# A change to a kernel

A Trainium2 kernel in raw Bass. Each change is traced through the code before it is run; then its result is given, and at the end why.

## The inputs

From the reference program:

~~~python
D_MODEL = 1024
BATCH = 1
SEQ = 512
DEPTH = 1
GRID_W = 64
CTX_LEN = 256
N_MOD = 6
NORM_EPS = 1e-6
FOURIER_GROUPS = 4
FOURIER_GROUP_DIM = 64
FOURIER_WIDTH = FOURIER_GROUPS * FOURIER_GROUP_DIM
DIFF_HEADS = 6
DIFF_HEAD_DIM = 64
DIFF_VALUE_DIM = 2 * DIFF_HEAD_DIM
DIFF_QK_WIDTH = DIFF_HEADS * 2 * DIFF_HEAD_DIM
DIFF_V_WIDTH = DIFF_HEADS * DIFF_VALUE_DIM
IN_WIDTH = FOURIER_WIDTH + 2 * DIFF_QK_WIDTH + DIFF_V_WIDTH
MIX_WIDTH = FOURIER_WIDTH + DIFF_V_WIDTH
QUERY_BLOCK = 128
ROPE_BASE = 10000.0
ROPE_AXIS_DIM = DIFF_HEAD_DIM // 2
N_EXPERTS = 64
TOP_K = 8
N_EXPERT_GROUPS = 8
TOP_K_GROUPS = 4
D_EXPERT = 256
ROUTED_SCALE = 2.5
EXPERT_BLOCK = 128
kernel_name = "hybrid_fourier_diffattn_moe_dit"
_drawn_inputs = setup_inputs
def setup_inputs(seed: int = 0) -> dict:
    key = jax.random.key(seed)
    ks = jax.random.split(key, 26)
    def nrm(k, shape, scale):
        return jax.random.normal(k, shape, jnp.float32) * scale
    def gain(k, shape):
        return 1.0 + 0.1 * jax.random.normal(k, shape, jnp.float32)
    d = D_MODEL
    return {
        "x": nrm(ks[0], (BATCH, SEQ, d), 1.0),
        "c": nrm(ks[1], (BATCH, d), 1.0),
        "ctx": nrm(ks[2], (BATCH, CTX_LEN, d), 1.0),
        "c_ctx": nrm(ks[3], (d,), 1.0),
        "w_mod": nrm(ks[4], (DEPTH, d, N_MOD * d), d ** -0.5),
        "b_mod": nrm(ks[5], (DEPTH, N_MOD * d), 0.02),
        "g_attn_pre": gain(ks[6], (DEPTH, d)),
        "g_attn_post": gain(ks[7], (DEPTH, d)),
        "w_in": nrm(ks[8], (DEPTH, d, IN_WIDTH), d ** -0.5),
        "w_fourier": nrm(ks[9], (DEPTH, FOURIER_GROUPS, FOURIER_GROUP_DIM, FOURIER_GROUP_DIM), FOURIER_GROUP_DIM ** -0.5),
        "lambda_q1": nrm(ks[10], (DEPTH, DIFF_HEAD_DIM), 0.1),
        "lambda_k1": nrm(ks[11], (DEPTH, DIFF_HEAD_DIM), 0.1),
        "lambda_q2": nrm(ks[12], (DEPTH, DIFF_HEAD_DIM), 0.1),
        "lambda_k2": nrm(ks[13], (DEPTH, DIFF_HEAD_DIM), 0.1),
        "g_subln": gain(ks[14], (DEPTH, DIFF_VALUE_DIM)),
        "w_out": nrm(ks[15], (DEPTH, MIX_WIDTH, d), MIX_WIDTH ** -0.5),
        "g_ffn_pre": gain(ks[16], (DEPTH, d)),
        "g_ffn_post": gain(ks[17], (DEPTH, d)),
        "w_router": nrm(ks[18], (DEPTH, d, N_EXPERTS), d ** -0.5),
        "router_bias": nrm(ks[19], (DEPTH, N_EXPERTS), 0.01),
        "w_gate": nrm(ks[20], (DEPTH, N_EXPERTS, d, D_EXPERT), d ** -0.5),
        "w_up": nrm(ks[21], (DEPTH, N_EXPERTS, d, D_EXPERT), d ** -0.5),
        "w_down": nrm(ks[22], (DEPTH, N_EXPERTS, D_EXPERT, d), D_EXPERT ** -0.5),
        "ws_gate": nrm(ks[23], (DEPTH, d, D_EXPERT), d ** -0.5),
        "ws_up": nrm(ks[24], (DEPTH, d, D_EXPERT), d ** -0.5),
        "ws_down": nrm(ks[25], (DEPTH, D_EXPERT, d), D_EXPERT ** -0.5),
    }
def setup_inputs(seed=0):
    import zlib
    import numpy as np
    out = dict(_drawn_inputs(seed))
    spreads = {}
    factors = {}
    for name, (base, spread) in spreads.items():
        noise = np.random.default_rng([zlib.crc32(name.encode()), seed]).standard_normal(out[name].shape)
        drawn = base * np.exp(spread * noise) if base else spread * noise
        out[name] = jnp.asarray(drawn.astype(out[name].dtype))
    for name, factor in factors.items():
        out[name] = (out[name] * factor).astype(out[name].dtype)
    return out
~~~

## The kernel

This version passes the check below. Parts that the changes do not touch are left out, as marked.

~~~python
import math
from contextlib import ExitStack
import concourse.bass as bass
from concourse import mybir
F32 = mybir.dt.float32
I32 = mybir.dt.int32
U32 = mybir.dt.uint32
ALU = mybir.AluOpType
ACT = mybir.ActivationFunctionType
AX = mybir.AxisListType.X
P = 128
D = 1024
KC = D // P
NLAT, NCTX = 512, 256
NT = NLAT // P
NCT = NCTX // P
NTOK = NLAT + NCTX
FW = 256
HEADS, HD = 6, 64
VD = 2 * HD
QKW = HEADS * VD
NE, TOPK, NGRP, TOPG = 64, 8, 8, 4
GE = NE // NGRP
DE = 256
MIXC = (FW + QKW) // P
EPS = 1e-6
LAM0 = 0.8 - 0.6 * math.exp(-0.3 * 0)
ROUTED_SCALE = 2.5
UNITS = HEADS * NT
U = 4
MAXOV = NLAT * TOPK // P - 1
# ... lines 32 to 37 stand in the diff
WBUF = 3 * GU_W
FRONT = 8 * 512
NFRONT = 5
RBUFS = 6
C_ID, C_TRI, C_IOTA, C_LT, C_V, C_CC, C_SC = 0, 128, 256, 448, 512, 544, 672
C_MAP = 800
C_ROW = 802
C_ALL = 803
def at(index, size):
    return slice(index, index + size) if isinstance(index, int) else bass.ds(index, size)
def need(eng, sem, value):
    if not (isinstance(value, int) and value <= 0):
        eng.wait_ge(sem, value)
def build(nc, A):
    ctx = ExitStack()
    sb = lambda name, shape, dt=F32: ctx.enter_context(nc.sbuf_tensor(name, shape, dt))
    sem = lambda name: ctx.enter_context(nc.semaphore(name))
    with ctx:
        xres = sb("xres", [P, NT, D])
        heap = sb("heap", [P, 2 * WBUF + NFRONT * FRONT])
# ... lines 58 to 60 left out
        freg = sb("freg", [P, 2560])
        grow = sb("grow", [P, 2, D])
        const = sb("const", [P, C_ALL])
# ... lines 64 to 75 left out
        wrt = sb("wrt", [P, KC, NE])
        rbias = sb("rbias", [P, NE])
        take = sb("take", [P, U], I32)
        put = sb("put", [P, U, 4], I32)
        ps = ctx.enter_context(nc.psum_tensor("ps", [P, 8, 512], F32))
        psf = ps[:].rearrange("p b n -> p (b n)")
        h2_dram = nc.dram_tensor("h2_rows", [NLAT, D], F32, kind="Internal").ap()
        y_dram = nc.dram_tensor("y_rows", [NLAT * TOPK, D], F32, kind="Internal").ap()
        hT = hreg[:].rearrange("p (c n) -> p c n", c=KC)
        mixT = hreg[:, 0:MIXC * NLAT]
        mixTv = mixT.rearrange("p (c n) -> p c n", c=MIXC)
        fg = hreg[:, 4096:6144].rearrange("p (t j s n) -> p t j s n", t=NT, j=2, s=2)
        hT2 = hreg[:, 0:KC * NLAT].rearrange("p (c n) -> p c n", c=KC)
        xg = hreg[:, 4096:6144].rearrange("p (s n) -> p s n", s=2)
        qreg = heap[:, 0:2 * WBUF]
        xn = qreg[:, 0:6144].rearrange("p (t n) -> p t n", t=NCT + NT)
        qT = qreg[:, 0:3072]
        kT = qreg[:, 3072:7680]
        vt = qreg[:, 7680:12288].rearrange("p (t n) -> p t n", t=NCT + NT)
        tmp1 = qreg[:, 6144:7168]
        h2 = qreg[:, 7168:9216].rearrange("p (s n) -> p s n", s=2)
        shy = qreg[:, 0:4096].rearrange("p (t n) -> p t n", t=NT)
# ... lines 98 to 104 stand in the diff
        ropeA = sreg[:, 0:1024].rearrange("p (s n) -> p s n", s=2)
        ropeB = sreg[:, 1024:2048].rearrange("p (s n) -> p s n", s=2)
        srow = sreg[:, 0:2048].rearrange("p (s n) -> p s n", s=2)
        xgT = sreg[:, 0:2048].rearrange("p (s c n) -> p s c n", s=2, c=KC)
        hmid = sreg[:, 2048:2560].rearrange("p (s n) -> p s n", s=2)
        smid = grow[:, 0].rearrange("p (t n) -> p t n", t=NT)
        hmT = sreg[:, 2560:3072].rearrange("p (s c n) -> p s c n", s=2, c=2)
        lamv = sreg[:, 2048:2304].rearrange("p (i d) -> p i d", i=4)
        wbd = sreg[:, 2304:2560].rearrange("p (j n) -> p j n", j=2)
        bd = sreg[:, 2560:3072].rearrange("p (j s n) -> p j s n", j=2, s=2)
        ropet = freg[:, 1024:1536].rearrange("p (t s d) -> p t s d", t=NT, s=2)
        qz = freg[:, 0:512].rearrange("p (s m n) -> p s m n", s=2, m=2)
        onrm = freg[:, 512:768].rearrange("p (s n) -> p s n", s=2)
        junk = freg[:, 768:896]
        silc = grow[:, 1, 0:256].rearrange("p (c s) -> p c s", c=KC)
        osb = grow[:, 1, 256:512].rearrange("p (s n) -> p s n", s=2)
        FT = freg[:, 0:1024].rearrange("p (j n) -> p j n", j=2)
        aT = freg[:, 1024:2560].rearrange("p (s n) -> p s n", s=2)
        sq = freg[:, 1024:2048]
        yb = freg[:, 0:2048].rearrange("p (s n) -> p s n", s=2)
        scT = freg[:, 0:256]
        gsil = freg[:, 2048:2560].rearrange("p (s n) -> p s n", s=2)
        ident = const[:, C_ID:C_ID + P]
        tri = const[:, C_TRI:C_TRI + P]
        iota = const[:, C_IOTA:C_IOTA + NB]
        cond_in, const_in, small_in, late_in = sem("cond_in"), sem("const_in"), sem("small_in"), sem("late_in")
        wbd_zero, wbd_in = sem("wbd_zero"), sem("wbd_in")
        x_in = [sem(f"x_in{t}") for t in range(NCT + NT)]
        item_in = [sem(f"item_in{s}") for s in range(NFRONT)]
        dve_step, pool_step = sem("dve_step"), sem("pool_step")
        setup = sem("setup")
        silc_ready, lam_sum, lam_exp = sem("silc_ready"), sem("lam_sum"), sem("lam_exp")
        squares, rms_ready, xn_ready = sem("squares"), sem("rms_ready"), sem("xn_ready")
        bd_done, bd_ready = sem("bd_done"), sem("bd_ready")
        mod_done, mod_ready = sem("mod_done"), sem("mod_ready")
        tlat_done, tctx_done = sem("tlat_done"), sem("tctx_done")
        hlat_raw, hctx_raw = sem("hlat_raw"), sem("hctx_raw")
        hlat_ready, hctx_ready = sem("hlat_ready"), sem("hctx_ready")
        proj_done, roped, rope_sum, copied = sem("proj_done"), sem("roped"), sem("rope_sum"), sem("copied")
        turn_done, turn_out = sem("turn_done"), sem("turn_out")
        g_done, g_ready, fmix_done, fmix_ready = sem("g_done"), sem("g_ready"), sem("fmix_done"), sem("fmix_ready")
        q_staged = sem("q_staged")
        s_done = [sem("s_done0"), sem("s_done1")]
        nmax = [sem("nmax0"), sem("nmax1")]
        exped = [sem("exped0"), sem("exped1")]
        combined, at_done = sem("combined"), sem("at_done")
        at_out = [sem("at_out_act"), sem("at_out_dve")]
        pv_done, o_copied, o_square, o_rms, o_normed = sem("pv_done"), sem("o_copied"), sem("o_square"), sem("o_rms"), sem("o_normed")
        ot_done, ot_out = sem("ot_done"), sem("ot_out")
        rowc_ready, row_done = sem("rowc_ready"), sem("row_done")
        row_out = [sem("row_out_act"), sem("row_out_dve")]
        pool_tick = sem("pool_tick")
        wo_done, y_square, y_rms, y_scaled, x1_ready = (sem(n) for n in ("wo_done", "y_square", "y_rms", "y_scaled", "x1_ready"))
        x1_square, x1_rms, h_scaled, h2_ready = (sem(n) for n in ("x1_square", "x1_rms", "h_scaled", "h2_ready"))
        h2_stored = [sem("h2_stored0"), sem("h2_stored1")]
        h2t_done, h2t_act, h2t_dve = sem("h2t_done"), sem("h2t_act"), sem("h2t_dve")
# ... lines 161 to 167 stand in the diff
        shd_in = sem("shd_in")
        w_in = [sem(f"w_in{s}") for s in range(U)]
        d_in = [sem(f"d_in{s}") for s in range(U)]
        take_ready, put_ready = sem("take_ready"), sem("put_ready")
        xg_in = [sem("xg_in0"), sem("xg_in1")]
        gu_done, gate_ready, mid_ready = sem("gu_done"), sem("gate_ready"), sem("mid_ready")
        mt_done, mt_out = sem("mt_done"), sem("mt_out")
        xt_done, xt_act, xt_dve = sem("xt_done"), sem("xt_act"), sem("xt_dve")
        dn_done, y_act, y_dve = sem("dn_done"), sem("y_act"), sem("y_dve")
        y_out = [sem("y_out0"), sem("y_out1")]
        moe_done = sem("moe_done")
        r_in = [sem(f"r_in{c}") for c in range(2 * NT)]
        r_red, r_sum, r_square, r_rms, r_scaled, r_gated, stored = (
            sem(n) for n in ("r_red", "r_sum", "r_square", "r_rms", "r_scaled", "r_gated", "stored"))
        r_fin = [sem("r_fin_pool"), sem("r_fin_dve")]
        CHUNK_TILES = [range(2, 6), range(2, 6), range(6), range(6), range(6)]
        proj_units = [(c, t) for c in range(5) for t in CHUNK_TILES[c]]
        chunk_end = [max(i for i, (c, _) in enumerate(proj_units) if c == k) + 1 for k in range(5)]
# ... lines 186 to 191 left out
        place = {name: i for i, (name, _, _) in enumerate(items)}
# ... lines 193 to 215 left out
                return [(v[:, 0], A["ws_gate"][0].rearrange("(p c) n -> p (c n)", c=KC)),
                        (v[:, 1], A["ws_up"][0].rearrange("(p c) n -> p (c n)", c=KC))]
            raise KeyError(name)
        def landed_shared(eng):
            i = place["shgu"]
            eng.wait_ge(item_in[i % NFRONT], 16 * (i // NFRONT + 2))
        shd = ring[:, 3 * WBUF:3 * WBUF + GU_W]
        def wbuf(s):
            k = 1 + (s + 2) % U
            return heap[:, k * WBUF:(k + 1) * WBUF]
        def gate_up(buf):
            return buf[:, 0:2 * GU_W].rearrange("p (w c n) -> p w c n", w=2, c=KC)
        def down(buf):
            return buf[:, 2 * GU_W:].rearrange("p (c n) -> p c n", c=2)
        def done_scatters(g, u):
            k = (u - 3) // 2 + 1 if (u - 1) % 2 == 0 else (u - 4) // 2 + 1
            return g * (32 * U // 2) + 32 * k
# ... lines 233 to 238 stand in the diff
        def halves(bank):
            return ps[:, bank].rearrange("p (a w n) -> p a w n", a=2, w=2)
        def hot(t):
# ... lines 242 to 248 stand in the diff
            n_rope = n_copy = n_turn = 0
            unit_free = []
            for i, (c, t) in enumerate(proj_units):
                bank, tok = i % 4, t * P
                rope = t >= NCT and c < 4
                width = (512, 512, 512, 256, 0)[c]
                slot = n_turn % 2
                if rope:
                    n_rope += 1
                    unit_free.append((roped, n_rope))
                    def dve_step_(e, i=i, c=c, t=t, bank=bank, width=width, slot=slot, n=n_turn):
                        e.wait_ge(proj_done, i + 1)
                        if n >= 2:
                            e.wait_ge(turn_done, n - 1)
                        lo = FW if c == 0 else 0
                        g = (width - lo) // HD
                        src = ps[:, bank, lo:width]
# ... lines 266 to 268 left out
                        e.tensor_tensor(a.rearrange("p (g d) -> p g d", d=HD), src.rearrange("p (g d) -> p g d", d=HD),
                                        cs, ALU.mult)
# ... lines 271 to 276 left out
                        for x in range(2):
                            snx = sn[:, x].unsqueeze(1).broadcast_to([P, g, 2, 16])
                            for half in range(2):
                                snh = sn[:, x, half].unsqueeze(1).broadcast_to([P, g, 16])
                                last = e.tensor_tensor(bv[:, :, x, half], sv[:, :, x, 1 - half], snh, ALU.mult)
# ... lines 282 to 333 left out
        def _(sp):
# ... lines 335 to 337 left out
            sp.dma_start(const[:], A["consts"]).then_inc(const_in, 16)
# ... lines 339 to 344 left out
            for i, (name, _, _) in enumerate(items):
                if i >= NFRONT:
                    _, used, count = items[i - NFRONT]
# ... lines 348 to 358 left out
            def next_expert(g, u):
                code = [sp.value_load(steer[0:1, at(u * (NB // U) + g - i, 1)], min_val=0,
                                      max_val=2 * (NE // U) - 1) for i in range(2)]
                return code[0] >> 1, code[1] >> 1
            def expert(number, u):
                return bass.ds(number.with_bounds(min_val=1, max_val=NE // U - 1) * U + u, 1)
            def load_gate_up(g, u):
                now, before = next_expert(g, u)
                sp.wait_ge(gu_done, g * U + (u - U + 1))
                with sp.If(now > before):
# ... lines 369 to 373 left out
            def load_down(g, u):
                now, before = next_expert(g, u)
                sp.wait_ge(dn_done, g * U + (u - U + 1))
                with sp.If(now > before):
# ... lines 378 to 389 left out
            turns = sp.value_load(steer[0:1, NB:NB + 1], min_val=0, max_val=TURNS - 1) + 1
            with sp.Fori(0, SPANS) as q:
                with sp.If(q * SPAN + 1 < turns):
                    with sp.Fori(1, SPAN + 1) as i:
                        g = (q * SPAN + i).with_bounds(min_val=1, max_val=TURNS - 1)
                        with sp.If(g < turns):
# ... lines 396 to 401 left out
            yv = y_dram.rearrange("(t p k) (h n) -> t h p k n", p=P, k=TOPK, h=2)
# ... lines 403 to 414 left out
        def _(act):
            col = lambda a: a.rearrange("(p c) -> p c", c=KC)
            small = [(bmod[:], A["b_mod"][0].rearrange("(m p c) -> p m c", m=6, c=KC)),
# ... lines 418 to 425 left out
            assert len(small) == NSMALL and len(late) == NLATE
            for dst, src in small:
# ... lines 428 to 575 left out
            turns = act.value_load(steer[0:1, NB:NB + 1], min_val=0, max_val=TURNS - 1) + 1
            with act.Fori(0, SPANS) as q:
                with act.If(q * SPAN + 1 < turns):
                    with act.Fori(1, SPAN + 1) as i:
                        g = (q * SPAN + i).with_bounds(min_val=1, max_val=TURNS - 1)
                        with act.If(g < turns):
# ... lines 582 to 595 left out
        def _(pe):
            mm = nc.tensor.matmul
            def modulation(m):
# ... lines 599 to 602 left out
                for k in range(KC):
                    if k == 4:
                        item_landed(pe, f"mod{m}1")
                    for g in range(4):
                        last = mm(ps[32 * g:32 * g + 32, 6 + m % 2, 0:256], silc[:, k],
# ... lines 608 to 630 left out
            def turn(k):
# ... lines 632 to 634 left out
                _, slot, nh, staged = turns[k]
# ... lines 636 to 643 left out
            for i, (c, t) in enumerate(proj_units):
# ... lines 645 to 648 left out
                for k in range(KC):
# ... lines 650 to 653 left out
                    last = mm(ps[:, i % 4], hT[:, k, t * P:(t + 1) * P], w[:, k], start=(k == 0), stop=(k == KC - 1))
                last.then_inc(proj_done, 1)
                if i == 0:
                    pe.wait_ge(wbd_in, 64)
                    for j in range(2):
                        for s in range(2):
                            last = mm(ps[:, 7, (2 * j + s) * P:(2 * j + s + 1) * P],
                                      const[:, (C_CC, C_SC)[s]:(C_CC, C_SC)[s] + P], wbd[:, j], start=True, stop=True)
# ... lines 662 to 666 left out
            pe.wait_ge(roped, sum(1 for s, _ in plan_proj["free"] if s is roped))
            pe.wait_ge(turn_out, n_turn)
            pe.wait_ge(bd_ready, 1)
            for t in range(NT):
                for j in range(2):
                    last = mm(ps[:, t, 256 * j:256 * j + 256], FT[:, j, t * P:(t + 1) * P],
# ... lines 673 to 677 left out
            for j in range(2):
                for t in range(NT):
                    for s in range(2):
                        last = mm(ps[:, 4 + j], fg[:, t, j, s], dft[:, s, t], start=(t == 0 and s == 0),
# ... lines 682 to 685 left out
            def scores(n, h, qt, m):
# ... lines 687 to 689 left out
                mm(ps[:, 2 * m], qz[:, qt % 2, m], kT[:, at(h * NTOK, 512)], start=True, stop=True)
                mm(ps[:, 2 * m + 1, 0:256], qz[:, qt % 2, m], kT[:, at(h * NTOK + 512, 256)],
                   start=True, stop=True).then_inc(s_done[m], 1)
            def values(n, h, qt):
# ... lines 694 to 696 left out
                for k in range(NCT + NT):
                    last = mm(ps[:, 6, 0:VD], aT[:, qt % 2, k * P:(k + 1) * P], vt[:, k, at(h * VD, VD)],
# ... lines 699 to 744 left out
            for i in range(8):
# ... lines 746 to 748 left out
                for c in range(4):
                    last = mm(ps[:, 4 + half, c * P:(c + 1) * P],
# ... lines 751 to 768 left out
            for t in range(NT):
                if t >= 2:
                    pe.wait_ge(y_scaled, t - 1)
                for n in range(2):
                    if t == 0 and n == 1:
                        item_landed(pe, "wo1")
                    for c in range(MIXC):
                        last = mm(ps[:, 2 * (t % 2) + n], mixTv[:, c, t * P:(t + 1) * P], w[n][:, c],
# ... lines 777 to 783 left out
            def shared_gu(t):
# ... lines 785 to 787 left out
                for k in range(KC):
                    last = mm(ps[:, t % 2], hT2[:, k, t * P:(t + 1) * P], gu[:, :, k], start=(k == 0), stop=(k == KC - 1))
                last.then_inc(sgu_done, 1)
            def shared_down(t):
# ... lines 792 to 802 left out
                for n in range(2):
                    for c in range(2):
                        last = mm(ps[:, 2 + n], hmT[:, t % 2, c], dn[:, c, n * 512:(n + 1) * 512],
# ... lines 806 to 812 left out
            for k in range(KC):
                for h in range(2):
                    last = mm(ps[NE * h:NE * h + NE, 7, 0:256], wrt[:, k], hT2[:, k, 256 * h:256 * h + 256],
                              start=(k == 0), stop=(k == KC - 1))
            last.then_inc(logits_done, 1)
            pe.wait_ge(scores_ready, 1)
            for j in range(2):
                last = nc.tensor.transpose(ps[:, 7, 256 + P * j:256 + P * j + P], scT[:, P * j:P * j + P], ident)
            last.then_inc(scores_turned, 1)
            shared_gu(1)
            pe.wait_ge(mask_ready, 1)
            mask = rt[:, 256:512].rearrange("p (t e) -> p t e", t=NT)
            for t in range(NT):
                mm(ps[:, 4, t * NE:(t + 1) * NE], tri, mask[:, t], start=True, stop=(t == 0))
                for s in range(t):
                    mm(ps[:, 4, t * NE:(t + 1) * NE], ones[:], mask[:, s], start=False, stop=(s == t - 1))
            for t in range(NT):
                last = mm(ps[:, 5, 0:NE], ones[:], mask[:, t], start=(t == 0), stop=(t == NT - 1))
# ... lines 831 to 844 stand in the diff
            for a in range(2):
                for n in range(2):
                    mm(ps[64 * n:64 * n + 64, 4 + a, 0:2 * NB], ident[:, 64 * a:64 * a + 64], table,
                       start=True, stop=True)
            mm(ps[0:1, 0, 0:NB], const[:, C_MAP + 1:C_MAP + 2], table[:, 0:NB], start=True, stop=True)
            for u in range(U):
                last = mm(ps[0:1, 0, NB + u * (NB // U):NB + (u + 1) * (NB // U)], freg[:, 224 + u:225 + u],
                          ident[:, 0:NB // U], start=True, stop=True)
            last.then_inc(table_spread, 1)
            def turn_x(n, s, k):
                pe.wait_ge(xg_in[s], 16 * (k + 1))
                for c in range(KC):
                    last = nc.tensor.transpose(ps[:, 4 + c // 4, (c % 4) * P:(c % 4 + 1) * P],
                                               xg[:, s].rearrange("p (j c) -> p j c", c=KC)[:, :, c], ident)
                last.then_inc(xt_done, 1)
            def pe_block(g, u):
                b = g * U + u
                first = isinstance(g, int) and b == 0
                code = pe.value_load(steer[0:1, at(u * (NB // U) + g, 1)], min_val=0, max_val=2 * (NE // U) - 1)
                if not first:
                    before = pe.value_load(steer[0:1, code_before(g, u)], min_val=0, max_val=2 * (NE // U) - 1)
# ... lines 866 to 870 left out
                def gate_up_half(a):
                    for k in range(KC):
                        for f in range(2):
                            last = mm(halves(u % 2)[64 * f:64 * f + 64, a], xgT[:, u % 2, k, 64 * a:64 * a + 64],
                                      gu[:, :, k, P * f:P * f + P], start=(k == 0), stop=(k == KC - 1))
                    return last
                with pe.If((code & 1) > 0):
# ... lines 878 to 884 left out
            def code_before(g, u):
                return at((u - 1) % U * (NB // U) + (g if u else g - 1), 1)
# ... lines 887 to 892 left out
            def down_turn(b, u, code):
# ... lines 894 to 898 left out
                def down_half(a):
                    m = hmT[:, (u - 1) % 2].rearrange("p a (c n) -> p a c n", c=2)
                    for c in range(2):
                        for n in range(2):
                            last = mm(ps[64 * n:64 * n + 64, 2 + a], m[:, a, c], dn[:, c, n * 512:(n + 1) * 512],
                                      start=(c == 0), stop=(c == 1))
                    return last
                with pe.If((code & 1) > 0):
                    down_half(1)
                down_half(0).then_inc(dn_done, 1)
            def pe_ending(g):
                code = pe.value_load(steer[0:1, code_before(g, 0)], min_val=0, max_val=2 * (NE // U) - 1)
# ... lines 911 to 919 left out
            turns = pe.value_load(steer[0:1, NB:NB + 1], min_val=0, max_val=TURNS - 1) + 1
            with pe.Fori(0, SPANS) as q:
                with pe.If(q * SPAN + 1 < turns):
                    with pe.Fori(1, SPAN + 1) as i:
                        g = (q * SPAN + i).with_bounds(min_val=1, max_val=TURNS - 1)
                        with pe.If(g < turns):
# ... lines 926 to 933 left out
        def _(dve):
            steps = [0]
            def link(ins):
                steps[0] += 1
                ins.then_inc(dve_step, 1)
                dve.wait_ge(dve_step, steps[0])
# ... lines 940 to 942 left out
            for t in range(NCT + NT):
# ... lines 944 to 946 left out
                dve.tensor_scalar(xn[:, t], src, nrm[:, 2, t:t + 1], None, ALU.mult).then_inc(xn_ready, 1)
# ... lines 948 to 963 left out
            dve.scalar_tensor_tensor(scl1[:], modc[:, 1], 1.0, gain[:, 0].unsqueeze(2).broadcast_to([P, KC, 2]),
                                     ALU.add, ALU.mult).then_inc(mod_ready, 1)
            dve.wait_ge(mod_ready, 3)
            for c in range(KC):
                dve.wait_ge(hlat_raw, c + 1)
                dve.tensor_scalar(hT[:, c, NCTX:], hT[:, c, NCTX:], scl1[:, c, 0:1], modc[:, 0, c, 0:1],
                                  ALU.mult, ALU.add).then_inc(hlat_ready, 1)
            dve.wait_ge(late_in, 16 * NLATE)
            for i in range(2):
                last = dve.tensor_tensor_reduce(out=junk[:, i * HD:(i + 1) * HD], in0=lamv[:, 2 * i], in1=lamv[:, 2 * i + 1],
                                                scale=1.0, scalar=0.0, op0=ALU.mult, op1=ALU.add,
# ... lines 975 to 980 left out
            dve.tensor_scalar(gsub[:, 1:2], gsub[:, 0:1], 1.0 - LAM0, None, ALU.mult).then_inc(setup, 1)
# ... lines 982 to 996 left out
            def dve_unit(h, u):
# ... lines 998 to 1000 left out
                for m in range(2):
                    dve.wait_ge(s_done[m], n + 1)
                    dve.tensor_reduce(st[:, m:m + 1], psf[:, 1024 * m:1024 * m + NTOK], AX, ALU.max, negate=True)\
# ... lines 1004 to 1009 left out
                alink(dve.scalar_tensor_tensor(st[:, 6:7], st[:, 2:3], lam[:, 4:5], st[:, 5:6], ALU.mult, ALU.mult), n, 1)
                dve.scalar_tensor_tensor(prob[:, u % 2, 0], prob[:, u % 2, 1], st[:, 6:7], prob[:, u % 2, 0],
                                         ALU.mult, ALU.add).then_inc(combined, 1)
# ... lines 1013 to 1024 left out
            dve.tensor_tensor(rowc[:, 0], modc[:, 2, :, 0], gain[:, 1], ALU.mult)
            dve.scalar_tensor_tensor(rowc[:, 1], modc[:, 4, :, 0], 1.0, gain[:, 2], ALU.add, ALU.mult)
            dve.tensor_copy(rowc[:, 2], modc[:, 3, :, 0])
            dve.tensor_tensor(rowc[:, 3], modc[:, 5, :, 0], gain[:, 3], ALU.mult).then_inc(rowc_ready, 1)
# ... lines 1029 to 1039 left out
            for t in range(NT):
# ... lines 1041 to 1044 left out
                dve.scalar_tensor_tensor(tmp1, psf[:, b * 512:b * 512 + D], nrm[:, 2, 6 + t:7 + t], grow[:, 0],
                                         ALU.mult, ALU.mult).then_inc(y_scaled, 1)
# ... lines 1047 to 1052 left out
                dve.scalar_tensor_tensor(h2[:, t % 2], xres[:, t], nrm[:, 2, 10 + t:11 + t], srow[:, 0],
                                         ALU.mult, ALU.mult).then_inc(h_scaled, 1)
# ... lines 1055 to 1058 left out
            sc = rt[:, 0:256]
            mask = rt[:, 256:512]
            sel, selm, selr, wn, sslot = (rt[:, 512 + 256 * i:768 + 256 * i] for i in range(5))
# ... lines 1062 to 1067 left out
            ovf = freg[:, 0:512]
            nb, bend, base = (ovf[:, 64 * i:64 * i + 64] for i in range(3))
            small = ovf[:, 192:256]
            ints = freg[:, 256:384].bitcast(I32)
            intl = freg[:, 384:416].bitcast(I32)
            cmp3 = freg[:, 416:480]
# ... lines 1074 to 1076 left out
            dve.wait_ge(scores_turned, 1)
            turned = ps[:, 7, 256:512].rearrange("p (j h e) -> p h j e", j=2, h=2)
            dve.tensor_tensor(sel.rearrange("p (h j e) -> p h j e", h=2, j=2), turned,
                              rbias[:].unsqueeze(1).unsqueeze(1).broadcast_to([P, 2, 2, NE]), ALU.add)
            link(dve.tensor_copy(sc.rearrange("p (h j e) -> p h j e", h=2, j=2), turned))
            for t in range(NT):
                for g in range(NGRP):
                    last = dve.max(out=m8[:, t, g], in_=sel[:, t * NE + g * GE:t * NE + (g + 1) * GE])
# ... lines 1085 to 1090 left out
            link(dve.tensor_tensor(t48(cmp2), other, own, ALU.is_equal))
            earlier = const[:, C_LT:C_LT + 64].unsqueeze(1).broadcast_to([P, NT, 64])
            link(dve.tensor_tensor(t4(cmp2), t4(cmp2), earlier, ALU.mult))
            link(dve.tensor_tensor(cmp1, cmp1, cmp2, ALU.add))
            link(dve.tensor_reduce(rank, cmp1.rearrange("p (g k) -> p g k", k=NGRP), AX, ALU.add))
            link(dve.tensor_scalar(rank, rank, float(TOPG), -1e30, ALU.is_ge, ALU.mult))
            link(dve.tensor_tensor(selm.rearrange("p (g e) -> p g e", e=GE), sel.rearrange("p (g e) -> p g e", e=GE),
                                   rank.unsqueeze(2).broadcast_to([P, NT * NGRP, GE]), ALU.add))
            for t in range(NT):
                last = dve.max(out=v8[:, 8 * t:8 * t + 8], in_=selm[:, t * NE:(t + 1) * NE])
            link(last)
            for t in range(NT):
                dve.max_index(idx[:, 8 * t:8 * t + 8], v8[:, 8 * t:8 * t + 8], selm[:, t * NE:(t + 1) * NE])
            for t in range(NT):
                last = dve.match_replace(selr[:, t * NE:(t + 1) * NE], v8[:, 8 * t:8 * t + 8],
                                         selm[:, t * NE:(t + 1) * NE], -3e38)
# ... lines 1107 to 1110 left out
            link(dve.tensor_tensor(selr, sc, mask, ALU.mult))
            link(dve.tensor_reduce(small[:, 0:4], t4(selr), AX, ALU.add))
            link(dve.tensor_scalar(small[:, 4:8], small[:, 0:4], 1e-20, None, ALU.add))
            link(dve.reciprocal(small[:, 8:12], small[:, 4:8]))
            link(dve.tensor_scalar(small[:, 12:16], small[:, 8:12], ROUTED_SCALE, None, ALU.mult))
            link(dve.tensor_tensor(t4(wn), t4(selr), small[:, 12:16].unsqueeze(2).broadcast_to([P, NT, NE]), ALU.mult))
            pick = scratch[:, 0:NT * TOPK * NE].rearrange("p (i e) -> p i e", e=NE)
            def pick_chosen(table_, out):
                for i in range(NT * TOPK):
                    t = i // TOPK
                    last = dve.scalar_tensor_tensor(pick[:, i], iota[:, 0:NE], idxf[:, i:i + 1],
                                                    table_[:, t * NE:(t + 1) * NE], ALU.is_equal, ALU.mult,
                                                    accum_out=out[:, i:i + 1])
                link(last)
            pick_chosen(wn, wkf)
            dve.wait_ge(pos_done, 1)
            link(dve.tensor_scalar(nb, ps[:, 5, 0:NE], float(P), 1.0, ALU.is_gt, ALU.add))
            link(dve.scalar_tensor_tensor(nb, ps[:, 5, 0:NE], float(2 * P), nb, ALU.is_gt, ALU.add))
            link(dve.scalar_tensor_tensor(nb, ps[:, 5, 0:NE], float(3 * P), nb, ALU.is_gt, ALU.add))
            lane = lambda v, u: v.rearrange("p (j u) -> p u j", u=U)[:, u]
            for u in range(U):
# ... lines 1132 to 1137 stand in the diff
            pick_chosen(sslot, skf)
            link(dve.tensor_copy(ints[:, 0:32], skf))
            dve.tensor_scalar(ints[:, 32:64], ints[:, 0:32], P - 1, None, ALU.bitwise_and)
            dve.tensor_scalar(intl, idx.bitcast(I32), U - 1, None, ALU.bitwise_and)
            dve.tensor_scalar(ints[:, 96:128], ints[:, 0:32], 8, 256 - U, ALU.logical_shift_right, ALU.bitwise_and)
            link(dve.tensor_scalar(ints[:, 64:96], ints[:, 0:32], 5, 7 * U, ALU.logical_shift_right, ALU.bitwise_and))
            link(dve.tensor_tensor(intl, intl, ints[:, 96:128], ALU.bitwise_or))
# ... lines 1145 to 1166 stand in the diff
            link(dve.tensor_copy(steer[:, NB:NB + 3], small[0:1, 40:43]))
            slots_flat = slots.rearrange("p b k -> p (b k)")
# ... lines 1169 to 1175 stand in the diff
            link(dve.tensor_scalar(emp, table[:, 0:NB], 0.0, SKIP, ALU.is_equal, ALU.mult))
            link(dve.scalar_tensor_tensor(rowf, table[:, 0:NB], -1.0, emp, ALU.add, ALU.add))
            rowi = freg[:, 1664:1664 + NB].bitcast(I32)
            link(dve.tensor_copy(rowi, rowf))
            link(dve.tensor_scalar(slots[:, :, 0], rowi, 3, None, ALU.logical_shift_right))
            take_tokens(0, 0)
            take_tokens(1, 1)
            dve.wait_ge(table_spread, 1)
            tv, tw = ps[:, 4:6, 0:NB], ps[:, 4:6, NB:2 * NB]
            e2 = freg[0:1, 1856:1856 + NB]
            link(dve.tensor_scalar(e2, ps[0:1, 0, NB:2 * NB], float(NE // U - 1), 2.0, ALU.min, ALU.mult))
            by_lane = lambda v: v.rearrange("p (u t) -> p u t", u=U)
            dve.scalar_tensor_tensor(by_lane(steer[:, 0:NB]), ps[0:1, 0, 0:NB].rearrange("p (t u) -> p u t", u=U), 0.0,
                                     by_lane(e2), ALU.is_gt, ALU.add).then_inc(steer_ready, 1)
            dve.tensor_copy(slots.bitcast(F32)[:, :, 3:5].rearrange("p b a -> p a b"), tw)
            link(dve.tensor_scalar(emp2, tv, 0.0, SKIP, ALU.is_equal, ALU.mult))
            link(dve.scalar_tensor_tensor(rowf2, tv, 2.0, emp2, ALU.mult, ALU.add))
            dve.tensor_scalar(slots[:, :, 1:3].rearrange("p b a -> p a b"), rowf2, const[:, C_MAP + 1:C_MAP + 2], -2.0,
# ... lines 1194 to 1201 left out
            def dve_block(g, u):
# ... lines 1203 to 1208 left out
                dve.tensor_tensor(two(hmid[:, u % 2]), halves(u % 2)[:, :, 1], two(gsil[:, u % 2]), ALU.mult)\
# ... lines 1210 to 1213 left out
            def y_evac(g, u):
# ... lines 1215 to 1218 left out
                dve.tensor_scalar(yb[:, (u - 1) % 2, 512:1024], ps[:, 3], w, None, ALU.mult).then_inc(y_dve, 1)
# ... lines 1220 to 1223 left out
            turns = dve.value_load(steer[0:1, NB:NB + 1], min_val=0, max_val=TURNS - 1) + 1
            with dve.Fori(0, SPANS) as q:
                with dve.If(q * SPAN + 1 < turns):
                    with dve.Fori(1, SPAN + 1) as i:
                        g = (q * SPAN + i).with_bounds(min_val=1, max_val=TURNS - 1)
                        with dve.If(g < turns):
# ... lines 1230 to 1232 left out
            def gate_half(t):
                dve.wait_ge(r_rms, t + 1)
                link(dve.scalar_tensor_tensor(dve_part(shy, t), dve_part(shy, t), nrm[:, 2, 14 + t:15 + t],
                                              dve_part(grow, 1), ALU.mult, ALU.mult))
                dve.tensor_tensor(dve_part(shy, t), dve_part(shy, t), dve_part(xres, t), ALU.add).then_inc(r_fin[1], 1)
            for c in range(2 * NT):
# ... lines 1239 to 1241 left out
                dve.tensor_reduce(rsum(c), ranks(c).rearrange("p k n -> p n k"), AX, ALU.add).then_inc(r_red, 1)
# ... lines 1243 to 1246 left out
        def _(pool):
            steps = [0]
            def link(ins):
                steps[0] += 1
                ins.then_inc(pool_step, 1)
                pool.wait_ge(pool_step, steps[0])
            link(pool.memset(mhalf[:], -0.5))
            def rms(i, ready):
                link(pool.tensor_scalar(nrm[:, 1, i:i + 1], nrm[:, 0, i:i + 1], 1.0 / D, EPS, ALU.mult, ALU.add))
# ... lines 1256 to 1261 left out
            def stage_q(n, h, qt):
                need(pool, s_done[1], n - 1)
                pool.tensor_tensor(qz[:, qt % 2], qT[:, at(h * NLAT + qt * P, P)].unsqueeze(1).broadcast_to([P, 2, P]),
                                   const[:, C_MAP:C_MAP + 2].unsqueeze(2).broadcast_to([P, 2, P]), ALU.mult)\
                    .then_inc(q_staged, 1)
            def o_rms_(n, qt):
                pool.wait_ge(o_square, n + 1)
                pool.sem_inc(pool_tick, 1)
                pool.tensor_scalar(stat[:, qt, 8:9], stat[:, qt, 7:8], 1.0 / VD, EPS, ALU.mult, ALU.add)\
# ... lines 1271 to 1274 left out
                pool.tensor_tensor(onrm[:, qt % 2], osb[:, qt % 2], stat[:, qt, 9:10].broadcast_to([P, P]), ALU.mult)\
# ... lines 1276 to 1295 left out
            o_rms_(UNITS - 2, 2)
            o_rms_(UNITS - 1, 3)
            steps[0] += UNITS
            for t in range(NT):
                pool.wait_ge(y_square, t + 1)
                rms(6 + t, y_rms)
                pool.wait_ge(x1_square, t + 1)
                rms(10 + t, x1_rms)
                pool.wait_ge(h_scaled, t + 1)
                pool.tensor_tensor(h2[:, t % 2], h2[:, t % 2], srow[:, 1], ALU.add).then_inc(h2_ready, 1)
            def shared_mid(t):
                pool.wait_ge(s_up, t + 1)
                pool.wait_ge(s_gate, t + 1)
                pool.tensor_tensor(smid[:, t], gsil[:, t % 2], sreg[:, 1024 + (t % 2) * DE:1024 + (t % 2) * DE + DE],
                                   ALU.mult).then_inc(s_mid, 1)
            def place_rows(t):
                if t >= 2:
                    pool.wait_ge(hot_used, t - 1)
# ... lines 1314 to 1320 stand in the diff
            shared_mid(1)
            pool.wait_ge(h2t_done, NT)
            pool.memset(xg, 0.0).then_inc(xg_zero, 1)
            pool.wait_ge(xg_zero, 1)
# ... lines 1325 to 1330 stand in the diff
            place_rows(3)
            def code_of(g, lane):
                return pool.value_load(steer[0:1, at(lane * (NB // U) + g, 1)], min_val=0, max_val=2 * (NE // U) - 1)
            def gather(b, u, code):
                pool.wait_ge(take_ready, b + 1)
                pool.sem_inc(pool_tick, 1)
                rows = lambda n: pool.indirect_dma_start(
                    xg[0:n, u % 2], None, h2_dram[:], bass.IndirectOffsetOnAxis(take[0:n, u % U:u % U + 1], 0),
                    bounds_check=NLAT - 1, oob_is_err=False).then_inc(xg_in[u % 2], 16)
                if code is None:
                    rows(P)
                else:
                    with pool.If((code & 1) > 0):
                        rows(P)
                    with pool.If((code & 1) < 1):
                        rows(P // 2)
            def pool_block(g, u):
                b = g * U + u
# ... lines 1349 to 1356 left out
            def scatter(b, u, code):
# ... lines 1358 to 1361 left out
                rows = lambda a, n: pool.indirect_dma_start(
# ... lines 1363 to 1365 left out
                    bounds_check=2 * NLAT * TOPK - 1, oob_is_err=False).then_inc(y_out[(u - 1) % 2], 16)
                rows(0, P)
                with pool.If((code & 1) > 0):
                    rows(1, P)
                with pool.If((code & 1) < 1):
# ... lines 1371 to 1379 left out
            turns = pool.value_load(steer[0:1, NB:NB + 1], min_val=0, max_val=TURNS - 1) + 1
            with pool.Fori(0, SPANS) as q:
                with pool.If(q * SPAN + 1 < turns):
                    with pool.Fori(1, SPAN + 1) as i:
                        g = (q * SPAN + i).with_bounds(min_val=1, max_val=TURNS - 1)
                        with pool.If(g < turns):
# ... lines 1386 to 1388 left out
            counts = [pool.value_load(steer[0:1, NB + 1 + i:NB + 2 + i], min_val=0, max_val=16 * U * TURNS)
# ... lines 1390 to 1393 left out
            for t in range(NT):
# ... lines 1395 to 1401 left out
                pool.tensor_tensor(pool_part(shy, t), pool_part(shy, t), pool_part(grow, 1), ALU.mult).then_inc(r_gated, 1)
# ... lines 1403 to 1406 left out
def shape_tables():
# ... lines 1408 to 1412 left out
    c[:, C_IOTA:C_IOTA + NB] = np.arange(NB)
# ... lines 1414 to 1416 left out
    t, k = np.arange(NT), np.arange(TOPK)
    c[:, C_V:C_V + 32] = ((t[None, :, None] * P + p[:, None, None]) * TOPK + k[None, None, :] + 1).reshape(P, 32)
# ... lines 1419 to 1449 left out
~~~

## The check

Each version is built for the chip and then run in the instruction-level simulator with its race detector on. The run must end, and the outputs must be finite and agree with the reference within bounds. A version can fail by a data race, a semaphore race, a deadlock, NaN or inf, wrong values, a read of memory that it has not written, or a refusal by the build. The simulator fills memory that was never written with NaN and refuses most reads of bytes that still belong to an earlier tile.

## Change 1, to the kernel above

~~~diff
--- before.py
+++ after.py
@@ -32,6 +32,7 @@
 TURNS = NE // U + MAXOV
 SPAN, SPANS = 6, 8
 assert SPAN * SPANS >= TURNS - 1
+EASY = 24
 NB = (TURNS + 1) * U
 SKIP = 100000.0
 GU_W = KC * DE
@@ -98,7 +99,7 @@
         rt = qreg[:, 4096:6144]
         gsum, rank, idxf, skf, wkf, pf, bf = (rt[:, 1792 + 32 * i:1824 + 32 * i] for i in range(7))
         slots = rt[:, 0:5 * NB].bitcast(I32).rearrange("p (b k) -> p b k", k=5)
-        steer = rt[0:1, 1408:1408 + NB + 3].bitcast(I32)
+        steer = rt[0:1, 1408:1408 + NB + 4].bitcast(I32)
         table = rt[:, 1024:1024 + 2 * NB]
         prob = sreg[:].rearrange("p (s m n) -> p s m n", s=2, m=2)
         xctx = sreg[:, 0:2048].rearrange("p (t n) -> p t n", t=NCT)
@@ -161,7 +162,7 @@
         logits_done, scores_ready, mask_ready, pos_done = sem("logits_done"), sem("scores_ready"), sem("mask_ready"), sem("pos_done")
         place_ready, places, table_copied, table_spread, xg_zero = (
             sem(n) for n in ("place_ready", "places", "table_copied", "table_spread", "xg_zero"))
-        scores_turned = sem("scores_turned")
+        scores_turned, longest_ready, table_zero = sem("scores_turned"), sem("longest_ready"), sem("table_zero")
         hot_ready, hot_used, slots_ready, steer_ready = sem("hot_ready"), sem("hot_used"), sem("slots_ready"), sem("steer_ready")
         sgu_done, s_gate, s_up, s_mid, smt_done, smt_out, sy_done, sy_out = (
             sem(n) for n in ("sgu_done", "s_gate", "s_up", "s_mid", "smt_done", "smt_out", "sy_done", "sy_out"))
@@ -233,6 +234,7 @@
         def ranks(c):
             k = 1 + c % RBUFS
             return heap[:, k * 4096:(k + 1) * 4096].rearrange("p (k n) -> p k n", k=TOPK)
+        DVE_PLACES = 3
         rsum = lambda c: sreg[:, 1024 + 512 * (c % 2):1536 + 512 * (c % 2)]
         part = lambda t, h: shy[:, t, 512 * h:512 * h + 512]
         pool_part, dve_part = (lambda v, t: v[:, t, 0:256]), (lambda v, t: v[:, t, 256:D])
@@ -242,7 +244,7 @@
             places_, blocks = ((freg[:, 512:512 + TOPK * P], qreg[:, D:D + TOPK * 2 * NB]),
                                (hreg[:, 0:TOPK * P], hreg[:, TOPK * P:TOPK * (P + 2 * NB)]))[t % 2]
             ph = places_.rearrange("p (k n) -> p k n", k=TOPK)
-            bvw = blocks.rearrange("p (k n) -> p k n", k=TOPK)
+            bvw = blocks.rearrange("p (k h w n) -> p k h w n", k=TOPK, h=2, w=2)
             return ph, bvw
         def proj_plan():
             pe_turns, act_steps, dve_steps, pool_steps = [], [], [], []
@@ -831,14 +833,20 @@
             last.then_inc(pos_done, 1)
             shared_gu(2)
             shared_gu(3)
+            pe.wait_ge(longest_ready, 1)
+            longest = pe.value_load(steer[0:1, NB + 3:NB + 4], min_val=0, max_val=TURNS)
+            def tables(t, h):
+                ph, bvw = hot(t)
+                for k in range(TOPK):
+                    last = mm(ps[:, 7, h * NB:h * NB + NB], ph[:, k], bvw[:, k, h].rearrange("p w n -> p (w n)"),
+                              start=(t == 0 and k == 0), stop=(t == NT - 1 and k == TOPK - 1))
+                return last
             for t in range(NT):
                 pe.wait_ge(hot_ready, t + 1)
                 pe.wait_ge(places, t + 1)
-                ph, bvw = hot(t)
-                for k in range(TOPK):
-                    last = mm(ps[:, 7, 0:2 * NB], ph[:, k], bvw[:, k], start=(t == 0 and k == 0),
-                              stop=(t == NT - 1 and k == TOPK - 1))
-                last.then_inc(hot_used, 1)
+                with pe.If(longest > EASY):
+                    tables(t, 1)
+                tables(t, 0).then_inc(hot_used, 1)
             pe.wait_ge(s_gate, 3)
             pe.wait_ge(s_up, 3)
             pe.wait_ge(table_copied, 1)
@@ -1132,6 +1140,8 @@
                 last = dve.tensor_tensor_scan(lane(bend, u), ones[:, 0:NE // U], lane(nb, u), 0.0, ALU.mult, ALU.add)
             link(last)
             link(dve.tensor_tensor(base, bend, nb, ALU.subtract))
+            link(dve.tensor_reduce(small[0:1, 43:44], bend[0:1, NE - U:NE], AX, ALU.max))
+            dve.tensor_copy(steer[:, NB + 3:NB + 4], small[0:1, 43:44]).then_inc(longest_ready, 1)
             pos = ps[:, 4, 0:256]
             link(dve.scalar_tensor_tensor(t4(sslot), base.unsqueeze(1).broadcast_to([P, NT, NE]), 1024.0, t4(pos),
                                           ALU.mult, ALU.add))
@@ -1145,22 +1155,32 @@
             dve.tensor_copy(pf, ints[:, 32:64])
             dve.tensor_tensor(bf, intl, ints[:, 64:96], ALU.add).then_inc(place_ready, 1)
             dve.wait_ge(place_ready, 1)
+            dve.wait_ge(longest_ready, 1)
+            longest = dve.value_load(steer[0:1, NB + 3:NB + 4], min_val=0, max_val=TURNS)
+            def block_rows(t, h):
+                _, bvw = hot(t)
+                blocks = iota[:, h * NB // 2:(h + 1) * NB // 2]
+                for k in range(TOPK):
+                    i = t * TOPK + k
+                    dve.tensor_scalar(bvw[:, k, h, 0], blocks, bf[:, i:i + 1], const[:, C_V + i:C_V + i + 1],
+                                      ALU.is_equal, ALU.mult)
+                    last = dve.tensor_scalar(bvw[:, k, h, 1], blocks, bf[:, i:i + 1], wkf[:, i:i + 1],
+                                             ALU.is_equal, ALU.mult)
+                return last
             for t in range(NT):
                 if t >= 2:
                     dve.wait_ge(hot_used, t - 1)
                 elif t == 1:
                     dve.wait_ge(sgu_done, NT)
-                _, bvw = hot(t)
-                for k in range(TOPK):
-                    i = t * TOPK + k
-                    dve.tensor_scalar(bvw[:, k, 0:NB], iota[:, 0:NB], bf[:, i:i + 1], const[:, C_V + i:C_V + i + 1],
-                                      ALU.is_equal, ALU.mult)
-                    last = dve.tensor_scalar(bvw[:, k, NB:2 * NB], iota[:, 0:NB], bf[:, i:i + 1], wkf[:, i:i + 1],
-                                             ALU.is_equal, ALU.mult)
+                with dve.If(longest > EASY):
+                    block_rows(t, 1)
+                ph, _ = hot(t)
+                for k in range(DVE_PLACES):
+                    dve.tensor_scalar(ph[:, k], iota[:, 0:P], pf[:, t * TOPK + k:t * TOPK + k + 1], None, ALU.is_equal)
+                last = block_rows(t, 0)
                 last.then_inc(hot_ready, 1)
             link(dve.tensor_scalar(cmp3, bend, const[:, C_ROW:C_ROW + 1], None, ALU.is_le))
             link(dve.tensor_reduce(small[:, 32:32 + U], cmp3.rearrange("p (j u) -> p u j", u=U), AX, ALU.add))
-            link(dve.tensor_reduce(small[0:1, 43:44], bend[0:1, NE - U:NE], AX, ALU.max))
             dve.tensor_scalar(small[0:1, 40:41], small[0:1, 43:44], -1.0, None, ALU.add)
             dve.tensor_scalar(small[0:1, 41:42], small[0:1, 43:44], 32.0 * U // 2, None, ALU.mult)
             link(dve.tensor_scalar(small[0:1, 42:43], small[0:1, 43:44], 16.0 * U // 2, 16.0, ALU.mult, ALU.add))
@@ -1169,7 +1189,12 @@
             def take_tokens(b, u):
                 dve.tensor_copy(take[:, u:u + 1], slots_flat[:, at(b * 5, 1)]).then_inc(take_ready, 1)
             dve.wait_ge(hot_used, NT)
-            dve.tensor_copy(table, ps[:, 7, 0:2 * NB]).then_inc(table_copied, 1)
+            dve.wait_ge(table_zero, 1)
+            half_table = lambda h: table.rearrange("p (w h n) -> p h w n", w=2, h=2)[:, h]
+            half_sums = lambda h: ps[:, 7, h * NB:h * NB + NB].rearrange("p (w n) -> p w n", w=2)
+            with dve.If(longest > EASY):
+                dve.tensor_copy(half_table(1), half_sums(1))
+            dve.tensor_copy(half_table(0), half_sums(0)).then_inc(table_copied, 1)
             dve.wait_ge(table_copied, 1)
             emp, rowf = freg[:, 512:512 + NB], freg[:, 704:704 + NB]
             emp2, rowf2 = (freg[:, 896 + 384 * i:896 + 384 * i + 2 * NB].rearrange("p (a n) -> p a n", a=2) for i in range(2))
@@ -1314,7 +1339,7 @@
                 elif t == 1:
                     pool.wait_ge(sgu_done, NT)
                 ph, _ = hot(t)
-                for k in range(TOPK):
+                for k in range(DVE_PLACES, TOPK):
                     last = pool.tensor_scalar(ph[:, k], iota[:, 0:P], pf[:, t * TOPK + k:t * TOPK + k + 1], None, ALU.is_equal)
                 last.then_inc(places, 1)
             shared_mid(0)
@@ -1325,6 +1350,7 @@
             shared_mid(2)
             pool.wait_ge(place_ready, 1)
             place_rows(0)
+            pool.memset(table, 0.0).then_inc(table_zero, 1)
             place_rows(1)
             shared_mid(3)
             place_rows(2)
~~~

### Trace

1. The hunks in order.
- `EASY = 24` is new.
- `steer` grows from NB+3 to NB+4 words.
- Semaphores `longest_ready` and `table_zero` are added.
- `DVE_PLACES = 3` is new.
- `bvw` becomes a five-axis view (k, h, w, n).
- PE loads `longest` and accumulates bank 7 as two halves, the upper one under an If.
- DVE reduces small[43] earlier and copies it to `steer[:, NB + 3]`.
- DVE loads `longest`, writes block rows by half, and writes three one-hots per tile.
- The old reduce of small[43] goes.
- The table copy is split and waits for `table_zero`.
- Pool writes one-hots 3 to 7 and clears `table`.

2. Sizes. MAXOV = 512*8/128 - 1 = 31, TURNS = 16 + 31 = 47, NB = 48*4 = 192, 2*NB = 384. `rt` is 2048 columns. `slots` covers columns 0:960 and `table` 1024:1408. `steer` now covers 1408:1604 of partition 0. The new word `steer[:, NB + 3]` is column 1408 + 195 = 1603.

3. Half views. `bvw` has TOPK*2*NB = 3072 columns, so n = 3072/(8*2*2) = 96 = NB/2. `iota[:, h * NB // 2:(h + 1) * NB // 2]` gives 0:96 and 96:192. A half of one k holds w=0 and w=1 side by side, 192 columns, which matches `ps[:, 7, h * NB:h * NB + NB]`. `half_table(h)` puts w at stride 192 and h at stride 96, so table[:, 0:192] is values and 192:384 is weights, as the later reads expect. The shapes agree.

4. Who else owns column 1603 when it is written? The DVE code has `sel, selm, selr, wn, sslot = (rt[:, 512 + 256 * i:768 + 256 * i] for i in range(5))`. For i = 4 this is columns 1536:1792, so `sslot` contains column 1603 as its column 67 (tile 1, expert 3), partition 0 included. The older steer words at 1600 to 1602 lie in it too, but they are written after `pick_chosen(sslot, skf)`, when `sslot` is dead. The new word is written before.

5. The order on DVE is `dve.tensor_copy(steer[:, NB + 3:NB + 4], small[0:1, 43:44]).then_inc(longest_ready, 1)`, then `link(dve.scalar_tensor_tensor(t4(sslot), ...))`. The second instruction writes all 256 columns of `sslot` on every partition. Nothing between them waits for PE, and the printed lines show no wait on the copy either: its increment goes to `longest_ready`, which DVE waits for only after `place_ready`.

6. The reader on PE is `pe.wait_ge(longest_ready, 1)`, then `pe.value_load(steer[0:1, NB + 3:NB + 4], ...)`. Is the read ordered before the write of `sslot`? DVE would have to wait on something PE signals after the load. The first such semaphore is `hot_used`, and DVE meets it only at t = 2, well after `sslot`. Is the read ordered after the write instead? `hot_ready` would give that, but PE waits for it after the load. `longest_ready` reaches 1 when the copy ends, before the write. So PE's read and DVE's write of partition 0, column 1603 are unordered. This is a data race on every schedule.

7. The values follow the race. PE first does `shared_gu(2)` and `shared_gu(3)`, so the load may see either the count or the fp32 bits of a slot number. DVE's own load comes after `place_ready`, hence after `sslot` was written. It reads base*1024 + position (or whatever the later `sslot` steps leave) as an int32. A nonzero float there is a very large integer, beyond max_val = 47 and above 24. PE and DVE could then choose different branches. What the builder does with a value over its bound is not shown.

8. Bank 7 with the upper half taken. At t = 0, `tables(0, 1)` starts with start at k = 0 and writes columns 192:384. Then `tables(0, 0)` also starts with start at k = 0, in the same bank and all quadrants. The Trainium skill's PSUM page says the first matmul's flag clears the written bits of the whole 2 KiB bank over the quadrants written. At t = 1, `tables(1, 1)` has no start and finds clear bits, so it overwrites instead of adding. The upper half loses tile 0. True counts are near 64 tokens per expert, so a lane of 16 experts sits a little above 16 blocks. The true `longest` is thus probably under 24 and the branch idle, but the clobbered word of step 7 can force it. This is a second fault, conditional.

9. Clearing `table` on Pool. The columns 1024:1408 overlap `selr` and the first 128 columns of `wn`. Both are last read by DVE before it increments `place_ready`, in the linked steps and `pick_chosen(wn, wkf)`. Pool waits for `place_ready` before `place_rows(0)` and the memset. DVE writes `table` only after `dve.wait_ge(table_zero, 1)`. This closes at that wait.

10. One-hots split between engines. DVE writes `ph` k = 0..2 and Pool k = 3..7, disjoint columns of 128. For t = 0 that is freg 512:896 against 896:1536. PE waits for both `hot_ready` and `places`. DVE's k = 0..2 precede its last `block_rows(t, 0)`, which carries `hot_ready`. Reuse at t = 2 needs `hot_used` 1 and at t = 3 needs 2, awaited on both sides. `hot_used` rides on the last matmul of `tables(t, 0)`, after the optional half, and matmuls complete in order. At t = 1, `sgu_done` at NT covers the hreg tile in both writers, because `block_rows(1, 1)` also sits after that wait.

11. `pf` as DVE's scalar operand. The instruction after `pf` carries `place_ready`, and DVE waits for it before any read. DVE is a strict FIFO, and the copy stands in front of the incrementing instruction. No fault appears here.

12. The moved reduce. `bend` row 0, columns 60:64 hold the totals of the four lanes, and `link(last)` follows the scans. small[43] is freg column 192 + 43 = 235, outside `ints` at 256 and the hot area at 512. Its later reads at 40 to 42 find it under the same name. The removed reduce took no separate wait with it.

13. Weighing. The certain fault is column 1603, shared by the new steer word and `sslot`: PE reads it with only `longest_ready` behind it, while DVE rewrites it with no wait on PE. Wrong branches and lost upper-half sums would follow, but they depend on timing and data. The forecast is that the race detector reports an unordered access to `steer[:, NB + 3]` first.

Verdict before the run: it fails with a data race (chance of passing: 4 in 100).

### Result

The version failed with a data race.

~~~text
RaceCondition: Single-core race (core 0)
WRITE(heap) without proper synchronization with prior op WRITE(heap) which is DVE instruction #413, but this WRITE is only synchronized with DVE instructions through #412.
Prior Instruction I-3990 : DVE TensorCopy wait:S[dve_step]>=85 out=[dt.int32@heap_set+5699:[[32768, 1], [1, 1]]] in=[dt.float32@freg_set+235:[[2560, 1], [1, 1]]]  update:S[longest_ready]++1
Current Instruction I-3991 : DVE TensorScalarPtr out=[dt.float32@heap_set+5632:[[32768, 128], [1, 256]]] in=[dt.float32@freg_set+128:[[2560, 128], [0, 4], [1, 64]], 1024, dt.float32@ps_set+2048:[[4096, 128], [1, 256]]] op0=AluOpType.mult reverse0=False op1=AluOpType.add reverse1=False apply_transpose=False is_tensor_scalar_addr=False is_scalar_tensor_tensor=True is_tensor_tensor_scan=False negate_second_output=False  update:S[dve_step]++1
~~~

## Trying a fix

Steps 4 and 5 found it: heap 5699 is 4096 + 1603, inside the write from 5632, and I-3991 lacks a wait on I-3990. The readers need `longest` intact too, so the word moves to unused `small` column 44, freg 236. Step 8's start flag is mended as well.

~~~diff
--- before.py
+++ after.py
@@ -100,5 +100,6 @@
         gsum, rank, idxf, skf, wkf, pf, bf = (rt[:, 1792 + 32 * i:1824 + 32 * i] for i in range(7))
         slots = rt[:, 0:5 * NB].bitcast(I32).rearrange("p (b k) -> p b k", k=5)
-        steer = rt[0:1, 1408:1408 + NB + 4].bitcast(I32)
+        steer = rt[0:1, 1408:1408 + NB + 3].bitcast(I32)
+        longest_word = freg[0:1, 236:237].bitcast(I32)
         table = rt[:, 1024:1024 + 2 * NB]
         prob = sreg[:].rearrange("p (s m n) -> p s m n", s=2, m=2)
@@ -835,17 +836,18 @@
             shared_gu(3)
             pe.wait_ge(longest_ready, 1)
-            longest = pe.value_load(steer[0:1, NB + 3:NB + 4], min_val=0, max_val=TURNS)
-            def tables(t, h):
+            longest = pe.value_load(longest_word, min_val=0, max_val=TURNS)
+            def tables(t, h, ks):
                 ph, bvw = hot(t)
-                for k in range(TOPK):
+                for k in ks:
                     last = mm(ps[:, 7, h * NB:h * NB + NB], ph[:, k], bvw[:, k, h].rearrange("p w n -> p (w n)"),
-                              start=(t == 0 and k == 0), stop=(t == NT - 1 and k == TOPK - 1))
+                              start=(t == 0 and h == 0 and k == 0), stop=(t == NT - 1 and k == TOPK - 1))
                 return last
             for t in range(NT):
                 pe.wait_ge(hot_ready, t + 1)
                 pe.wait_ge(places, t + 1)
+                tables(t, 0, range(TOPK - 1))
                 with pe.If(longest > EASY):
-                    tables(t, 1)
-                tables(t, 0).then_inc(hot_used, 1)
+                    tables(t, 1, range(TOPK))
+                tables(t, 0, range(TOPK - 1, TOPK)).then_inc(hot_used, 1)
             pe.wait_ge(s_gate, 3)
             pe.wait_ge(s_up, 3)
@@ -1142,5 +1144,5 @@
             link(dve.tensor_tensor(base, bend, nb, ALU.subtract))
             link(dve.tensor_reduce(small[0:1, 43:44], bend[0:1, NE - U:NE], AX, ALU.max))
-            dve.tensor_copy(steer[:, NB + 3:NB + 4], small[0:1, 43:44]).then_inc(longest_ready, 1)
+            dve.tensor_copy(longest_word, small[0:1, 43:44]).then_inc(longest_ready, 1)
             pos = ps[:, 4, 0:256]
             link(dve.scalar_tensor_tensor(t4(sslot), base.unsqueeze(1).broadcast_to([P, NT, NE]), 1024.0, t4(pos),
@@ -1157,5 +1159,5 @@
             dve.wait_ge(place_ready, 1)
             dve.wait_ge(longest_ready, 1)
-            longest = dve.value_load(steer[0:1, NB + 3:NB + 4], min_val=0, max_val=TURNS)
+            longest = dve.value_load(longest_word, min_val=0, max_val=TURNS)
             def block_rows(t, h):
                 _, bvw = hot(t)
~~~

Column 236 lies between the `small` words 43 and `ints` at 256, and no printed write touches it before both loads. `yb` covers it only after the tables. Only the lower half's first matmul now starts bank 7, before the upper half, and `hot_used` still follows both. Left-out lines might use column 236, or the interleaved halves might be refused, but the remaining waits look closed. Chance of passing: 83 in 100.

The patched version passed the check.

The pass confirms that the move of the count word removes the reported race; the patched version was not run on a chip. By the code the patch cures the race and gives up no overlap or part of the change. No run tested the bank 7 hunk alone, and whether the inputs took the upper branch is not shown, so that hunk is not proven. That column 236 is free rests partly on left-out lines, as the forecast said.

## Why change 1 failed

A word that stays live across a rewrite of its scratch buffer needs columns of its own: waiting for the copy would order the two writes but not save the value for the loads. That follows from the code. Before the change the count stayed in `small`, and `steer` was written only after `pick_chosen(sslot, skf)`.

The second rule is the Trainium skill's, on its PSUM page: of accumulation groups open at the same time in one bank and quadrant, at most the matmul issued first there may carry the start flag. A later start clears the written bits of a group that still has sums to add; once a group is complete, a new start does not harm its data.

A chip is exposed too: if PE and DVE disagree on the branch, DVE can copy stale bank 7 sums, or skip a half that PE multiplies (not run).

The trace in hindsight. The forecast of a data race was right. Steps 4 and 5 decided it, and both hold. Steps 6 and 13 put PE's read in front, while the reported pair is DVE's two writes, which step 5 had described; the PE pair is real by the code but not named in the message.

Step 8 holds by the PSUM page, though the failing run ended without reporting it. The patched version mends the start flag in the code. Steps 9 and 10 are consistent with the pass, though step 9 leans partly on left-out DVE lines.

To carry over. When a change adds a word to a buffer that shares scratch columns, or moves a write earlier, compute its absolute column and list every overlapping view still to be written before the last read. A semaphore on the write orders the readers that wait for it, but does not hold back a later overwrite. The overwrite must be ordered after the write and after its last reader.
